# A change to a kernel

A Trainium2 kernel in raw Bass. Each change is traced through the code before it is run; then its result is given, and at the end why.

## The inputs

From the reference program:

~~~python
D_MODEL = 1024
BATCH = 1
SEQ = 256
DEPTH = 2
MEM_LEN = 256
Q_BLOCK = 128
RMS_EPS = 1e-6
SSM_WIDTH = D_MODEL // 2
SSM_GROUP = 16
SSM_GROUPS = SSM_WIDTH // SSM_GROUP
SSM_STATE = 64
SB_HEADS = 8
SB_HEAD_DIM = 64
SB_WIDTH = SB_HEADS * SB_HEAD_DIM
DA_HEADS = 4
DA_QK_DIM = 64
DA_V_DIM = 2 * DA_QK_DIM
DA_QK_WIDTH = DA_HEADS * 2 * DA_QK_DIM
DA_WIDTH = DA_HEADS * DA_V_DIM
ROT_DIM = DA_QK_DIM // 4
ROPE_THETA = 500000.0
N_BRANCH = 3
BRANCH_WIDTH = 512
XA_HEADS = 4
XA_HEAD_DIM = 128
XA_WIDTH = XA_HEADS * XA_HEAD_DIM
MLP_HIDDEN = 4 * D_MODEL
IN_SPLITS = (SSM_WIDTH, SB_WIDTH, SB_WIDTH, SB_WIDTH, DA_QK_WIDTH, DA_QK_WIDTH, DA_WIDTH, N_BRANCH * D_MODEL)
N_IN = sum(IN_SPLITS)
kernel_name = 'hybrid_s5_stickbreak_diffattn_gated'
~~~

The reference program's inputs, by name, type and shape:

~~~text
x: float32 [1, 256, 1024]
mem: float32 [1, 256, 1024]
positions: int32 [1, 256]
norm_mix: float32 [2, 1024]
w_in: float32 [2, 1024, 6656]
ssm_lam_re: float32 [2, 32, 64]
ssm_lam_im: float32 [2, 32, 64]
ssm_log_dt: float32 [2, 32]
ssm_b_re: float32 [2, 32, 64, 16]
ssm_b_im: float32 [2, 32, 64, 16]
ssm_c_re: float32 [2, 32, 16, 64]
ssm_c_im: float32 [2, 32, 16, 64]
ssm_d: float32 [2, 512]
ssm_w_glu: float32 [2, 512, 1024]
diff_lambda: float32 [2, 4, 64]
diff_subln: float32 [2, 128]
w_branch: float32 [2, 3, 512, 1024]
w_out: float32 [2, 1024, 1024]
norm_cross: float32 [2, 1024]
norm_mem: float32 [2, 1024]
w_xq: float32 [2, 1024, 512]
w_xkv: float32 [2, 1024, 1024]
w_xo: float32 [2, 512, 1024]
norm_mlp: float32 [2, 1024]
w_up: float32 [2, 1024, 4096]
w_down: float32 [2, 4096, 1024]
norm_final: float32 [1024]
~~~

## The kernel

This version passes the check below. Parts that the changes do not touch are left out, as marked.

~~~python
import math
from contextlib import ExitStack
import numpy as np
import concourse.bass as bass
from concourse import mybir
ALU = mybir.AluOpType
ACT = mybir.ActivationFunctionType
AX = mybir.AxisListType
F32 = mybir.dt.float32
F32R = mybir.dt.float32r
I32 = mybir.dt.int32
P = 128
DEPTH, D, T = 2, 1024, 256
NT = T // P
KD = D // P
BW = 512
KB = BW // P
HIDDEN = 4 * D
SB_HEADS, HD = 8, 64
DA_HEADS = 4
XA_HEADS = 4
ROT, ROT_HALF = 16, 8
ROPE_THETA = 500000.0
RMS_EPS = 1e-6
GROUPS, GC, STATES = 32, 16, 64
STILES = GROUPS * STATES // P
SSM_STEPS = STILES // 2
BIG, NEG = 3.0e38, -1.0e30
TWO_PI = 2 * math.pi
PI_HI = float(np.float32(6.28125))
PI_MID = float(np.float32(TWO_PI - 6.28125))
PI_LO = float(np.float32(TWO_PI - 6.28125 - float(np.float32(TWO_PI - 6.28125))))
PI_SAFE = float(np.nextafter(np.float32(math.pi), np.float32(0)))
ROUND = 1.5 * 2.0 ** 23
CW = 1024
LO, HI = 10, 6
AHEAD = HI // 2
def pool_cols(u):
    return 512 if u == 0 else 64 if 3 <= u < 10 else 384
R_MIX, R_CROSS, R_MEM, R_MLP, R_D, R_SUBLN, R_LRE, R_LIM, R_DT, R_END = 0, 8, 16, 24, 32, 36, 37, 53, 96, 112
def plan():
    units, name = [], {}
    def add(key, *u):
        name[key] = len(units)
        units.append(u)
    def wide(key, mat, kind, c0, n=2):
        for i in range(n):
            if kind == "T":
                add((key, i), mat, "T", KD, 256, 0, c0 + 256 * i)
            else:
                add((key, i), mat, "N", 4, 512, 4 * (i % 2), c0 + 512 * (i // 2))
    wide("u", "w_in", "T", 0)
    wide("sq", "w_in", "T", 512)
    wide("sk", "w_in", "T", 1024)
    wide("sv", "w_in", "N", 1536)
    wide("dq", "w_in", "N", 2048)
    wide("dk", "w_in", "N", 2560)
    wide("dv", "w_in", "N", 3072)
    for n in (1, 2, 0):
        wide(("gate", n), "w_in", "T", 3584 + D * n, 4)
    add(("glu", 1), "ssm_w_glu", "T", KB, 512, 0, 512)
    add(("glu", 0), "ssm_w_glu", "T", KB, 512, 0, 0)
    for cb in range(2):
        for n in (1, 2, 0):
            add(("branch", cb, n), ("w_branch", n), "T", KB, 512, 0, 512 * cb)
    wide("wout", "w_out", "N", 0, 4)
    wide("xk", "w_xkv", "T", 0)
    wide("xq", "w_xq", "T", 0)
    wide("xv", "w_xkv", "N", BW)
    for cb in range(2):
        add(("xo", cb), "w_xo", "N", 4, 512, 0, 512 * cb)
    def up(g):
        for i in range(2):
            add(("up", g, i), "w_up", "T", KD, 256, 0, 512 * g + 256 * i)
    def down(g):
        for cb in range(2):
            add(("down", g, cb), "w_down", "N", 4, 512, 4 * g, 512 * cb)
    groups = HIDDEN // 512
    up(0)
    for g in range(1, groups):
        up(g)
        down(g - 1)
    down(groups - 1)
    return units, name
UNITS, AT_UNIT = plan()
NU = len(UNITS)
NC = 2 * NU
def side_stages():
    side = {u: [] for u in range(-1, NU)}
    def after(u, *stage):
        side[u].append(stage)
    after(-1, "spread")
    after(-1, "turn_x", "mix", 0)
    after(-1, "turn_x", "mix", 1)
    after(-1, "params")
    after(-1, "stats", "mix", 0)
    after(-1, "stats", "mix", 1)
    after(-1, "norm", "mix")
    after(0, "ssm_angle")
    after(1, "ssm_f")
    for k in range(8):
        after(2 + k // 2, "ssm_pow", k)
    after(6, "ssm_rot0")
    after(2, "ssm_ct")
    after(3, "ssm_b")
    after(5, "ssm_bt")
    for h in range(SB_HEADS):
        after(6 + h, "sb_s", h)
        after(7 + h, "sb_u", h)
        after(8 + h, "sb_p", h)
    after(10, "rope", 0)
    after(15, "turn", 0)
    after(12, "rope", 1)
    after(15, "turn", 1)
    for i in range(SSM_STEPS):
        after(7 + 2 * i, "ssm_in", i)
        after(8 + 2 * i, "ssm_rot", i)
        after(min(10 + 2 * i, 23), "ssm_out", i)
    after(23, "gelu")
    for j in range(2 * DA_HEADS):
        after(16 + j, "da_s", j)
        after(17 + j, "da_t", j)
        after(18 + j, "da_p", j)
    after(21, "da_c", 0)
    after(22, "da_n", 0)
    after(25, "da_o", 0)
    after(25, "da_c", 1)
    after(25, "da_n", 1)
    after(27, "da_o", 1)
    after(33, "memg")
    after(AT_UNIT["wout", 1], "stats", "cross", 0)
    after(AT_UNIT["wout", 3], "stats", "cross", 1)
    after(AT_UNIT["wout", 3], "turn_x", "cross", 0)
    after(AT_UNIT["xk", 0], "turn_x", "cross", 1)
    after(AT_UNIT["xk", 0], "norm", "cross")
    xq = AT_UNIT["xq", 0]
    for h in range(XA_HEADS):
        after(xq + h // 2, "xa_s", h)
        after(xq + 1 + h // 2, "xa_t", h)
    for h in range(XA_HEADS):
        after(xq + h // 2, "xa_w", h)
    for h in range(XA_HEADS):
        after(xq + 3, "xa_p", h)
    after(AT_UNIT["xo", 0], "stats", "mlp", 0)
    after(AT_UNIT["xo", 1], "turn_x", "mlp", 0)
    after(AT_UNIT["xo", 1], "turn_x", "mlp", 1)
    after(AT_UNIT["xo", 1], "stats", "mlp", 1)
    after(AT_UNIT["xo", 1], "norm", "mlp")
    return side
SIDE = side_stages()
ACT_PREP_EARLY = set(range(0, 16)) | set(range(AT_UNIT["up", 0, 0], NU))
DVE_PREP_EARLY = set(range(0, 5)) | set(range(AT_UNIT["up", 0, 0], NU))
ACT_EVAC_LAST = set(range(17, 23))
PREP_BEFORE_EVAC = set(range(AT_UNIT["up", 0, 0], NU))
_RANK = {"da_o": -1, "da_t": 1, "sb_p": 0, "da_p": 0, "sb_u": 1, "sb_s": 2, "da_s": 2, "da_c": 3, "da_n": 3,
         "ssm_in": 4, "ssm_rot": 5, "ssm_out": 6}
for _u in range(7, 27):
    SIDE[_u].sort(key=lambda s: _RANK.get(s[0], 7))
def unit_banks(key):
    if key[0] in ("u", "sq", "sk", "xk", "xq") or isinstance(key[0], tuple):
        return ["T0", "T1"][key[1] % 2:][:1]
    if key[0] in ("sv", "dq", "dk", "dv", "xv"):
        return ["T0", "T1"]
    if key[0] == "glu":
        return ["T0", "T1"] if key[1] else ["A0", "A1"]
    if key[0] == "branch":
        return {1: ["T0", "T1"], 2: ["A0", "A1"], 0: ["A2", "A3"]}[key[2]]
    if key[0] == "wout":
        return ["A0", "A1"] if key[1] < 2 else ["A2", "A3"]
    if key[0] == "xo":
        return ["A2", "A3"] if key[1] == 0 else ["A0", "A1"]
    if key[0] == "up":
        return ["T0", "T1"][key[2]:][:1]
    return ["A0", "A1"] if key[2] == 0 else ["A2", "A3"]
def opens(key):
    if key[0] in ("sv", "dq", "dk", "dv", "xv"):
        return key[1] == 0
    if key[0] == "wout":
        return key[1] % 2 == 0
    if key[0] == "down":
        return key[1] == 0
    return True
def closes(key):
    if key[0] in ("sv", "dq", "dk", "dv", "xv"):
        return key[1] == 1
    if key[0] == "wout":
        return key[1] % 2 == 1
    if key[0] == "down":
        return key[1] == HIDDEN // 512 - 1
    return True
TURN_BANKS = ["X0", "X1", "A2", "A3"]
def stage_banks(s):
    return {
        "params": ["T0"], "norm": ["A1"], "ssm_bt": ["A0", "A1"], "ssm_ct": ["A2", "A3"],
        "sb_s": ["X0"], "sb_u": ["X1"], "turn": ["X0", "X1"], "ssm_in": ["A0", "A1"],
        "da_s": ["X0", "X1"], "da_t": ["X1"], "da_o": ["X1"],
    }.get(s[0]) or (
        TURN_BANKS[2 * s[2]:2 * s[2] + 2] if s[0] == "turn_x" else
        ["A3"] if s[0] == "sb_p" and s[1] % 2 == 0 else
        ["A2"] if s[0] == "ssm_out" and s[1] % 2 == 0 else
        ["A3"] if s[0] == "da_p" and s[1] % 4 == 0 else
        [["X0", "A0", "A1", "A2"][s[1]]] if s[0] == "xa_s" else
        [["X1", "X0"][s[1] % 2]] if s[0] == "xa_t" else
        [["A0", "A1", "A3", "A2"][s[1]]] if s[0] == "xa_p" else [])
KEYS = [None] * NU
for _k, _i in AT_UNIT.items():
    KEYS[_i] = _k
BANKS = ["A0", "A1", "A2", "A3", "T0", "T1", "X0", "X1"]
USES = {b: [] for b in BANKS}
for _u in range(-1, NU):
    if _u >= 0 and opens(KEYS[_u]):
        for _b in unit_banks(KEYS[_u]):
            USES[_b].append(KEYS[_u] if KEYS[_u][0] != "down" else ("down",))
    for _s in SIDE[_u]:
        for _b in stage_banks(_s):
            USES[_b].append(_s)
OWN_SIGNAL = ("ssm_out", "sb_p", "da_p")
FULLS = {b: [k for k in USES[b] if not (k in AT_UNIT or k == ("down",) or k[0] in OWN_SIGNAL)] for b in BANKS}
class Signal:
    def __init__(self, ctx, nc, name, per_layer, credit=0, step=1):
        self.sem = ctx.enter_context(nc.semaphore(name))
        self.name, self.per_layer, self.credit, self.step, self.made = name, per_layer, credit, step, 0
    def value(self, layer, n):
        return layer * (self.per_layer * self.step) + (n * self.step + self.credit)
class Steps:
    def __init__(self, order, layer=None):
        self.order, self.n, self.last, self.layer = order, 0, None, layer
    def mid(self):
        self.n += 1
        self.last = (self.order, self.n)
        return self.order, 1
    def sig(self, signal, n=None):
        signal.made += 1
        n = signal.made - self.layer * signal.per_layer if n is None else n
        self.last = (signal.sem, signal.value(self.layer, n))
        return signal.sem, 1
    def mark(self, milestones):
        milestones.n += 1
        self.last = (milestones.order, milestones.n)
        return milestones.order, 1
    def at(self, signal, n):
        return signal.sem, signal.value(self.layer, n)
    def mine(self):
        return self.last
def hybrid_trunk(nc, a, out):
    with ExitStack() as ctx:
        def sb(name, shape, dt=F32):
            return ctx.enter_context(nc.sbuf_tensor("s_" + name, shape, dt))
        def sem(name):
            return ctx.enter_context(nc.semaphore(name))
        def signal(name, per_layer, credit=0, step=1):
            s = Signal(ctx, nc, name, per_layer, credit, step)
            signals.append(s)
            return s
        signals = []
        ring = -(-nc.sbuf_base // 32) * 32
        w_lo = [sb(f"w_lo{i}", [P, CW], F32R) for i in range(LO)]
        raw = [nc.alloc_sbuf_tensor_at(f"s_raw{i}", [P, CW], F32, offset=ring + 4 * CW * i) for i in range(LO)]
        w_hi = [sb(f"w_hi{i}", [P, CW], F32R) for i in range(HI)]
        x = sb("x", [P, NT, D])
        memT = sb("memT", [P, KD, T])
        hT_hi, hT_lo = sb("hT_hi", [P, KD, T], F32R), sb("hT_lo", [P, KD, T], F32R)
        bT_hi, bT_lo = sb("bT_hi", [P, 12, T], F32R), sb("bT_lo", [P, 12, T], F32R)
        gates = sb("gates", [P, 16, T])
        qk = sb("qk", [P, KD, T])
        uT = sb("uT", [P, KB, T])
        vN = sb("vN", [P, NT, BW])
        gates0 = [vN[:, :, :].rearrange("p t (k n) -> p (t k) n", n=T), qk[:, 4:8, :]]
        dT = qk
        dv = sb("dv", [P, NT, BW])
        bt = sb("bt", [P, 2, 4, P])
        ct = sb("ct", [P, 2, 4, P])
        pw1 = sb("pw1", [P, 2, STILES, 16])
        pw16 = sb("pw16", [P, 2, STILES, 16])
        rot = sb("rot", [P, 2, 2, 512])
        v_re_im = sb("v_re_im", [P, 2, 512])
        s_re_im = sb("s_re_im", [P, 2, 512])
        tmp = sb("tmp", [P, 2, 512])
        ptmp = sb("ptmp", [P, 512])
        att = sb("att", [P, 2560])
        masks = sb("masks", [P, 3 * P])
        mask_s = masks[:, 0:2 * P]
        mask_n = masks[:, P:3 * P]
        tri = sb("tri", [P, P])
        ones = sb("ones", [P, P])
        ident = sb("ident", [P, P])
        gmask = sb("gmask", [P, P])
        gmaskT = sb("gmaskT", [P, P])
        prm = sb("prm", [P, P])
        ldt = sb("ldt", [P, 2])
        eps = sb("eps", [P, 2])
        col = sb("col", [P, R_END])
        small = sb("small", [P, 24, STILES])
        stat = sb("stat", [P, 64])
        rope = sb("rope", [P, 2, NT, ROT_HALF])
        lam_all = sb("lam_all", [P, 2, DEPTH])
        lam = sb("lam", [P, 2])
        h_buf = gates[:, 0:8, :]
        xn = gates[:, 0:8, :].rearrange("p (t k) n -> p t (k n)", t=NT)
        dN = [gates[:, 8 + 4 * i:12 + 4 * i, :].rearrange("p (t k) n -> p t (k n)", t=NT) for i in range(2)]
        bN = gates[:, 0:4, :].rearrange("p (r k) n -> p r (k n)", r=2)
        cN = gates[:, 4:8, :].rearrange("p (r k) n -> p r (k n)", r=2)
        b_raw = s_re_im[:, :, 0:256]
        sg = s_re_im[:, :, :].rearrange("p r (k n) -> p (r k) n", n=T)
        z_b = [att[:, 768 * i:768 * i + 384] for i in range(2)]
        nl_b = [att[:, 768 * i + 384:768 * i + 768] for i in range(2)]
        p_b = [att[:, 1536 + 512 * i:2048 + 512 * i].rearrange("p (c n) -> p c n", c=2) for i in range(2)]
        pT_b = [att[:, 1024 + 256 * i:1280 + 256 * i] for i in range(2)]
        o_b = att[:, 512:1024]
        squares = [att[:, 2048:2560], ptmp[:, :]]
        e_b = [rot[:, h // 2, h % 2, :].rearrange("p (t n) -> p t n", t=NT) for h in range(XA_HEADS)]
        def merged(cb):
            return (bT_hi[:, 0:4, :], bT_lo[:, 0:4, :]) if cb == 0 else (hT_hi[:, 4:8, :], hT_lo[:, 4:8, :])
        def macc(cb, j):
            return rot[:, cb, j, :]
        eT_b = [att[:, 512 * i:512 * i + 512].rearrange("p (m n) -> p m n", m=2) for i in range(XA_HEADS)]
        r_b = [att[:, 512 * i:512 * i + 512] for i in range(2)]
        q_b = [att[:, 1024 + 512 * i:1536 + 512 * i] for i in range(2)]
        bank = {b: ctx.enter_context(nc.psum_tensor("p_" + b, [P, 512], F32)) for b in BANKS}
        full = {b: signal(f"{b}_full", len(FULLS[b])) for b in BANKS}
        free = {b: signal(f"{b}_free", len(USES[b]), credit=1) for b in BANKS}
        raw_landed = [sem(f"raw_landed{i}") for i in range(LO)]
        hi_made = signal("w_hi_made", NC)
        lo_made = signal("w_lo_made", NC)
        lo_made_pool = signal("w_lo_made_pool", sum(2 * (pool_cols(u) > 0) for u in range(NU)))
        chunk_done = signal("chunk_done", NC)
        prm_landed = signal("prm_landed", 9, step=16)
        mat_landed = signal("mat_landed", 6, step=16)
        prm_spread = signal("prm_spread", 1)
        prm_read = signal("prm_read", 1, credit=1)
        norm_r0 = signal("norm_r0", 3)
        norm_ss = signal("norm_ss", 3 * NT * 2)
        diag_ready = signal("diag_ready", 3 * NT)
        norm_hi = signal("norm_hi", 3 * KD)
        h_ready = signal("h_ready", 3 * KD // 2)
        dt_ready, lam_dt = signal("dt_ready", 1), signal("lam_dt", 1)
        decay_ready, angle_ready = signal("decay_ready", 1), signal("angle_ready", 1)
        cs_ready, b_ready = signal("cs_ready", 1), signal("b_ready", 1)
        rot_ready = signal("rot_ready", SSM_STEPS)
        rot_used = signal("rot_used", SSM_STEPS, credit=2)
        s_ready = signal("s_ready", SSM_STEPS)
        v_ready = signal("v_ready", SSM_STEPS)
        s_im_ready = signal("s_im_ready", SSM_STEPS)
        s_used = signal("s_used", SSM_STEPS, credit=1)
        gelu_hi, gelu_ready = signal("gelu_hi", KB), signal("gelu_ready", KB)
        rope_done = signal("rope_done", 2)
        ln_ready, nl_ready = signal("ln_ready", SB_HEADS), signal("nl_ready", SB_HEADS)
        w_ready, sbp_done = signal("w_ready", SB_HEADS), signal("sbp_done", SB_HEADS)
        sb_hi = signal("sb_hi", SB_HEADS // 2)
        NJ = NT * DA_HEADS
        dmax_ready, dexp_ready = signal("dmax_ready", NJ), signal("dexp_ready", NJ)
        dw_ready, dap_done = signal("dw_ready", NJ), signal("dap_done", NJ)
        oss_ready, o_r0, on_ready = signal("oss_ready", NT), signal("o_r0", NT), signal("on_ready", NT)
        da_hi = signal("da_hi", NT)
        glu_hi, glu_ready = signal("glu_hi", 2), signal("glu_ready", 2)
        gate_ready = signal("gate_ready", 4)
        mg_made, mg_hi, mg_ready = signal("mg_made", 4), signal("mg_hi", 4), signal("mg_ready", 4)
        mem_hi, mem_ready = signal("mem_hi", KD), signal("mem_ready", KD)
        xmax_ready, xw_ready = signal("xmax_ready", XA_HEADS), signal("xw_ready", XA_HEADS)
        xo_hi = signal("xo_hi", XA_HEADS)
        NUP = 2 * (HIDDEN // 512)
        sq_made, hid_hi, hid_ready = signal("sq_made", NUP), signal("hid_hi", NUP), signal("hid_ready", NUP)
        act_order, dve_order, pool_order = sem("act_order"), sem("dve_order"), sem("pool_order")
        x_landed, mem_landed = sem("x_landed"), sem("mem_landed")
        pos_landed, lam_landed = sem("pos_landed"), sem("lam_landed")
        sp_held = sem("sp_held")
        nf_landed, stored = sem("nf_landed"), sem("stored")
        consts_made = sem("consts_made")
        pre_pe, pre_act, pre_dve = sem("pre_pe"), sem("pre_act"), sem("pre_dve")
        end_act, end_dve = sem("end_act"), sem("end_dve")
        def full_at(b, stage):
            return full[b], FULLS[b].index(stage) + 1
        def before(b, use):
            return free[b], USES[b].index(use)
        def freed(b, use):
            return free[b], USES[b].index(use) + 1
        def chunk_src(g):
            l, c = divmod(g, NC)
            mat, kind, kt, cols, k0, c0 = UNITS[c // 2]
            m = a["w_branch"][l, mat[1]] if isinstance(mat, tuple) else a[mat][l]
            k0 += kt // 2 * (c % 2)
            return m.rearrange("(k p) n -> p k n", p=P)[:, k0:k0 + kt // 2, c0:c0 + cols]
        def wslot(tile, u):
            return tile.rearrange("p (k n) -> p k n", k=UNITS[u][2] // 2)
        def pooled(u):
            return sum(2 * (pool_cols(i) > 0) for i in range(u + 1))
        def f32(ap):
            return ap.bitcast(F32)
        gain_row = {"mix": R_MIX, "cross": R_CROSS, "mlp": R_MLP}
        NORMS = ["mix", "cross", "mlp"]
        SS, R0, VV, TT, RSTD = (stat[:, 2 * i:2 * i + 2] for i in range(5))
        SS1, SS0V = stat[:, 36:38], stat[:, 38:40]
        r_row = tmp[:, 1, 0:T]
        dg = [tmp[:, 0, t * P:t * P + P] for t in range(NT)]
        DNB = [stat[:, 10 + 2 * i:12 + 2 * i] for i in range(2)]
        DMX = stat[:, 14:16]
        DRS = [stat[:, 16 + 2 * i:18 + 2 * i] for i in range(2)]
        DRR, DR2 = stat[:, 20:22], stat[:, 22:23]
        XRS = [stat[:, 24 + 2 * i:26 + 2 * i] for i in range(XA_HEADS)]
        XNB = [stat[:, 32 + 2 * i:34 + 2 * i] for i in range(XA_HEADS)]
        OSS, OR0, OVV, OTT, ORSTD = (stat[:, 40 + 4 * i:44 + 4 * i] for i in range(5))
        GSUB = stat[:, 60:61]
        XSCALE, DSCALE = float(P) ** -0.5, float(HD) ** -0.5
        DT, LD, TH, DECAY, KK, THR, THA, SIN, COS, LBR, LBI, DEN, T1, T2, FR, FI = (small[:, i, :] for i in range(16))
        ROPE_ANGLE = small[:, 23, :]
        def norm_input(which, half, t):
            if which == "mix":
                return free[f"A{2 * half + t}"], 0
            if which == "cross":
                return freed(f"A{2 * half + t}", ("wout", 2 * half))
            return freed(f"A{2 * (1 - half) + t}", ("xo", half))
        def x_part(t, key):
            cb = {"wout": lambda: key[1] // 2, "xo": lambda: key[1], "down": lambda: key[2]}[key[0]]()
            return x[:, t, 512 * cb:512 * cb + 512]
        def coming(l, u):
            if u < 0:
                return list(range(AHEAD)) if l == 0 else []
            n = l * NU + u + AHEAD
            return [n] if n < DEPTH * NU else []
        block = ctx.enter_context(nc.Block())
        @block.sync
        def _(sp):
            sp.dma_start(xn, a["mem"][0].rearrange("(t p) d -> p t d", p=P)).then_inc(mem_landed, 16)
            sp.dma_start(x[:, :, :], a["x"][0].rearrange("(t p) d -> p t d", p=P)).then_inc(x_landed, 16)
            sp.wait_ge(consts_made, 1)
            def load_chunk(g):
                if g >= LO:
                    sp.wait_ge(chunk_done.sem, g - LO + 1)
                sp.dma_start(wslot(raw[g % LO][:, :], g % NC // 2), chunk_src(g)).then_inc(raw_landed[g % LO], 16)
            def load(dst, src, landed):
                landed.made += 1
                sp.dma_start(dst, src).then_inc(landed.sem, 16)
            for l in range(DEPTH):
                st = Steps(None, l)
                for c in range(NC):
                    load_chunk(l * NC + c)
                    if c == 1:
                        sp.wait_ge(*st.at(prm_read, 0))
                        for r, name, rows in ((R_MIX, "norm_mix", KD), (R_CROSS, "norm_cross", KD),
                                              (R_MEM, "norm_mem", KD), (R_MLP, "norm_mlp", KD), (R_D, "ssm_d", KB),
                                              (R_SUBLN, "diff_subln", 1)):
                            load(prm[r:r + rows, :], a[name][l].rearrange("(r n) -> r n", n=P), prm_landed)
                        load(prm[R_LRE:R_LRE + 16, :], a["ssm_lam_re"][l].rearrange("(i g) s -> i (g s)", g=2),
                             prm_landed)
                        load(prm[R_LIM:R_LIM + 16, :], a["ssm_lam_im"][l].rearrange("(i g) s -> i (g s)", g=2),
                             prm_landed)
                        load(ldt[R_DT:R_DT + 16, :], a["ssm_log_dt"][l].rearrange("(i g) -> i g", g=2), prm_landed)
                    if c == 9:
                        sp.wait_ge(*st.at(h_ready, KD // 2))
                        for r, nm in enumerate(("ssm_b_re", "ssm_b_im")):
                            load(b_raw[:, r, :].rearrange("p (i c) -> p i c", c=GC),
                                 a[nm][l].rearrange("(i g) s c -> (g s) i c", g=2), mat_landed)
                        for r, nm in enumerate(("ssm_c_re", "ssm_c_im")):
                            for half in range(2):
                                load(cN[:, r, :].rearrange("p (k h s) -> p k h s", h=2, s=STATES)[:, :, half, :],
                                     a[nm][l].rearrange("(k g) c s -> (g c) k s", g=8), mat_landed)
            sp.wait_ge(chunk_done.sem, chunk_done.value(DEPTH - 1, 2 * AT_UNIT["up", 2, 0]))
            sp.dma_start(uT[:, :, :].rearrange("p k n -> p (k n)"), a["norm_final"].partition_broadcast(P))\
              .then_inc(nf_landed, 16)
            for t in range(NT):
                sp.wait_ge(end_dve, 7 + t)
                sp.dma_start(out[0].rearrange("(t p) d -> p t d", p=P)[:, t, :], xn[:, t, :]).then_inc(stored, 16)
            sp.wait_ge(stored, 16 * NT)
        @block.gpsimd
        def _(pool):
            for s in signals:
                if s.credit:
                    pool.sem_inc(s.sem, s.credit)
            cst = Steps(consts_made)
            nc.gpsimd.memset(prm[:, :], 0.0).then_inc(*cst.mid())
            nc.gpsimd.memset(ident[:, :], 0.0).then_inc(*cst.mid())
            nc.gpsimd.memset(tri[:, :], 1.0).then_inc(*cst.mid())
            nc.gpsimd.memset(ones[:, :], 1.0).then_inc(*cst.mid())
            nc.gpsimd.memset(masks[:, :], BIG).then_inc(*cst.mid())
            nc.gpsimd.memset(gmaskT[:, :], 0.0).then_inc(*cst.mid())
            pool.wait_ge(*cst.mine())
            nc.gpsimd.affine_select(out=ident[:, :], in_=ident[:, :], compare_op=ALU.not_equal, fill=1.0, base=0,
                                          pattern=[[-1, P]], channel_multiplier=1).then_inc(*cst.mid())
            nc.gpsimd.affine_select(out=tri[:, :], in_=tri[:, :], compare_op=ALU.is_ge, fill=0.0, base=0,
                                          pattern=[[-1, P]], channel_multiplier=1).then_inc(*cst.mid())
            nc.gpsimd.affine_select(out=mask_s[:, 0:P], in_=mask_s[:, 0:P], compare_op=ALU.is_ge,
                                          fill=NEG, base=-1, pattern=[[1, P]], channel_multiplier=-1)\
                                              .then_inc(*cst.mid())
            nc.gpsimd.affine_select(out=mask_n[:, P:T], in_=mask_n[:, P:T], compare_op=ALU.is_ge, fill=NEG,
                                          base=0, pattern=[[-1, P]], channel_multiplier=1).then_inc(*cst.mid())
            for half in range(2):
                pool.wait_ge(*cst.mine())
                nc.gpsimd.memset(gmaskT[64 * half:64 * half + 64, :].rearrange(
                    "p (g h c) -> p g h c", h=2, c=GC)[:, :, half, :], 1.0).then_inc(*cst.mid())
            pool.wait_ge(*cst.mine())
            for l in range(DEPTH):
                st = Steps(pool_order, l)
                pool.sem_clear(pool_order)
                def tt(o, i0, i1, op=ALU.mult):
                    return nc.gpsimd.tensor_tensor(o, i0, i1, op)
                def prep(u):
                    c = CW - pool_cols(u % NU)
                    for g in (2 * u, 2 * u + 1):
                        if c < CW:
                            pool.wait_ge(hi_made.sem, g + 1)
                            tt(w_lo[g % LO][:, c:], raw[g % LO][:, c:], f32(w_hi[g % HI][:, c:]), ALU.subtract).then_inc(*st.sig(lo_made_pool))
                cur = [small[:, 16:18, :], small[:, 18:20, :]]
                def power(k):
                    table, n = (pw1 if k < 4 else pw16), 1 << (k % 4)
                    if k == 0:
                        pool.wait_ge(*st.at(cs_ready, 1))
                        tt(cur[0][:, 0, :], COS, ones[:, 0:STILES]).then_inc(*st.mid())
                        tt(cur[0][:, 1, :], SIN, ones[:, 0:STILES]).then_inc(*st.mid())
                        for tb in (pw1, pw16):
                            nc.gpsimd.memset(tb[:, 0, :, 0:1], 1.0).then_inc(*st.mid())
                            nc.gpsimd.memset(tb[:, 1, :, 0:1], 0.0).then_inc(*st.mid())
                        pool.wait_ge(*st.mine())
                    c = cur[k % 2]
                    cr = c[:, 0, :].unsqueeze(2).broadcast_to([P, STILES, n])
                    ci = c[:, 1, :].unsqueeze(2).broadcast_to([P, STILES, n])
                    er, ei = table[:, 0, :, 0:n], table[:, 1, :, 0:n]
                    def part(i):
                        return ptmp[:, 128 * i:128 * i + STILES * n].rearrange("p (s n) -> p s n", n=n)
                    tt(part(0), er, cr).then_inc(*st.mid())
                    tt(part(1), ei, ci).then_inc(*st.mid())
                    tt(part(2), er, ci).then_inc(*st.mid())
                    tt(part(3), ei, cr).then_inc(*st.mid())
                    sq = [small[:, 20 + i, :] for i in range(3)]
                    if k < 7:
                        tt(sq[0], c[:, 0, :], c[:, 0, :]).then_inc(*st.mid())
                        tt(sq[1], c[:, 1, :], c[:, 1, :]).then_inc(*st.mid())
                        tt(sq[2], c[:, 0, :], c[:, 1, :]).then_inc(*st.mid())
                    pool.wait_ge(*st.mine())
                    tt(table[:, 0, :, n:2 * n], part(0), part(1), ALU.subtract).then_inc(*st.mid())
                    tt(table[:, 1, :, n:2 * n], part(2), part(3), ALU.add).then_inc(*st.mid())
                    if k < 7:
                        nxt = cur[(k + 1) % 2]
                        tt(nxt[:, 0, :], sq[0], sq[1], ALU.subtract).then_inc(*st.mid())
                        tt(nxt[:, 1, :], sq[2], sq[2], ALU.add).then_inc(*st.mid())
                    pool.wait_ge(*st.mine())
                def rotations(i):
                    pool.wait_ge(*st.at(rot_used, i - 1))
                    ar, ai = (pw16[:, r, 2 * i:2 * i + 2, :].unsqueeze(3).broadcast_to([P, 2, 16, 16]) for r in (0, 1))
                    br, bi = (pw1[:, r, 2 * i:2 * i + 2, :].unsqueeze(2).broadcast_to([P, 2, 16, 16]) for r in (0, 1))
                    o = [rot[:, i % 2, r, :].rearrange("p (s a b) -> p s a b", a=16, b=16) for r in (0, 1)]
                    pt = ptmp[:, :].rearrange("p (s a b) -> p s a b", a=16, b=16)
                    tt(o[0], ar, br).then_inc(*st.mid())
                    tt(pt, ai, bi).then_inc(*st.mid())
                    pool.wait_ge(*st.mine())
                    tt(o[0], o[0], pt, ALU.subtract).then_inc(*st.mid())
                    tt(o[1], ar, bi).then_inc(*st.mid())
                    pool.wait_ge(*st.mine())
                    tt(pt, ai, br).then_inc(*st.mid())
                    pool.wait_ge(*st.mine())
                    tt(o[1], o[1], pt, ALU.add).then_inc(*st.sig(rot_ready))
                def states_im(i):
                    cs, sn = rot[:, i % 2, 0, :], rot[:, i % 2, 1, :]
                    pool.wait_ge(*st.at(s_used, i))
                    pool.wait_ge(*st.at(v_ready, i + 1))
                    tt(s_re_im[:, 1, :], v_re_im[:, 0, :], sn).then_inc(*st.mid())
                    tt(ptmp[:, :], v_re_im[:, 1, :], cs).then_inc(*st.mid())
                    pool.wait_ge(*st.mine())
                    tt(s_re_im[:, 1, :], s_re_im[:, 1, :], ptmp[:, :], ALU.add).then_inc(*st.sig(s_im_ready))
                def rotate(w):
                    key = ("dq", "dk")[w]
                    pool.wait_ge(*st.at(*freed("T0", (key, 0))))
                    pool.wait_ge(*st.at(*freed("T1", (key, 0))))
                    v = dN[w].rearrange("p t (c d) -> p t c d", d=HD)
                    t1, t2 = v[:, :, :, 0:ROT_HALF], v[:, :, :, ROT_HALF:ROT]
                    cs = [rope[:, i, :, :].unsqueeze(2).broadcast_to([P, NT, 8, ROT_HALF]) for i in (0, 1)]
                    h = [ptmp[:, 128 * i:128 * i + 128].rearrange("p (t c d) -> p t c d", t=NT, c=8) for i in (0, 1)]
                    tt(h[0], t2, cs[1]).then_inc(*st.mid())
                    tt(h[1], t1, cs[1]).then_inc(*st.mid())
                    pool.wait_ge(*st.mine())
                    tt(t1, t1, cs[0]).then_inc(*st.mid())
                    tt(t2, t2, cs[0]).then_inc(*st.mid())
                    pool.wait_ge(*st.mine())
                    tt(t1, t1, h[0], ALU.subtract).then_inc(*st.mid())
                    tt(t2, t2, h[1], ALU.add).then_inc(*st.sig(rope_done))
                for u in range(-1, NU):
                    for n in coming(l, u):
                        prep(n)
                    for s in SIDE[u]:
                        if st.last:
                            pool.wait_ge(*st.mine())
                        if s[0] == "ssm_pow":
                            power(s[1])
                        elif s[0] == "ssm_rot0":
                            rotations(0)
                        elif s[0] == "ssm_in" and s[1] + 1 < SSM_STEPS:
                            rotations(s[1] + 1)
                        elif s[0] == "ssm_rot":
                            states_im(s[1])
                        elif s[0] == "rope":
                            rotate(s[1])
                pool.wait_ge(*st.mine())
        @block.scalar
        def _(act):
            def fn(o, i, f=ACT.Copy, **kw):
                return nc.scalar.activation(o, i, f, **kw)
            ast = Steps(pre_act)
            act.dma_start(att[:, 0:512], a["diff_lambda"].rearrange("l k n -> (l k n)").partition_broadcast(P))\
               .then_inc(lam_landed, 16)
            act.dma_start(stat[:, 62:64].bitcast(I32), a["positions"][0].rearrange("(t p) -> p t", p=P),
                          allow_slow_non_contiguous=True).then_inc(pos_landed, 16)
            act.preload_act_table_set("natural_log_exp_and_others")
            act.wait_ge(pre_dve, 1)
            act.wait_ge(mem_landed, 16)
            for t in range(NT):
                fn(memT[:, 4 * t:4 * t + 4, :].rearrange("p k n -> p (k n)"), xn[:, t, :], ACT.Square,
                        accum_out=SS[:, t:t + 1]).then_inc(*ast.mid())
                act.wait_ge(*ast.mine())
            fn(R0, SS, ACT.Ln, scale=1.0 / D, bias=eps[:, 0:1]).then_inc(*ast.mid())
            act.wait_ge(*ast.mine())
            fn(R0, R0, ACT.Exp, scale=-0.5).then_inc(*ast.mid())
            act.wait_ge(*ast.mine())
            act.wait_ge(pre_dve, 2)
            fn(stat[:, 28:32], stat[:, 24:28], ACT.Exp).then_inc(*ast.mid())
            act.wait_ge(*ast.mine())
            act.wait_ge(x_landed, 16)
            act.wait_ge(pre_dve, 4)
            for l in range(DEPTH):
                st = Steps(act_order, l)
                act.sem_clear(act_order)
                act.preload_act_table_set("natural_log_exp_and_others")
                def prep(u):
                    for g in (2 * u, 2 * u + 1):
                        act.wait_ge(raw_landed[g % LO], 16 * (g // LO + 1))
                        if g >= HI:
                            act.wait_ge(chunk_done.sem, g - HI + 1)
                        fn(w_hi[g % HI][:, :], raw[g % LO][:, :]).then_inc(*st.sig(hi_made, g + 1 - l * NC))
                def stats(which, half):
                    for t in range(NT):
# ... lines 629 to 643 left out
                def norm(which):
                    if which == "mix":
                        act.wait_ge(*st.at(*freed("T0", ("params",))))
                    g = gain_row[which]
                    for j, b in enumerate(TURN_BANKS):
                        act.wait_ge(*st.at(*freed(b, ("turn_x", which, j // 2))))
                        for k in (2 * j, 2 * j + 1):
                            fn(hT_hi[:, k, :], h_buf[:, k, :], ACT.Identity,
                               scale=col[:, g + k:g + k + 1]).then_inc(*st.sig(norm_hi))
                def ssm_angle():
                    fn(DT, col[:, R_DT:R_DT + 16], ACT.Exp).then_inc(*st.sig(dt_ready))
                    act.wait_ge(*st.at(lam_dt, 1))
                    fn(DECAY, LD, ACT.Exp).then_inc(*st.sig(decay_ready))
                def ssm_cos():
                    act.wait_ge(*st.at(angle_ready, 1))
                    fn(THA, THR, ACT.Abs).then_inc(*st.mid())
                    fn(SIN, THR, ACT.Sin).then_inc(*st.mid())
                    act.wait_ge(*st.mine())
                    fn(COS, THA, ACT.Sin, scale=-1.0, bias=eps[:, 1:2]).then_inc(*st.sig(cs_ready))
                    rp = [rope[:, i, :, :].rearrange("p t j -> p (t j)") for i in (0, 1)]
                    fn(rp[0], ROPE_ANGLE, ACT.Abs).then_inc(*st.mid())
                    fn(rp[1], ROPE_ANGLE, ACT.Sin).then_inc(*st.mid())
                    act.wait_ge(*st.mine())
                    fn(rp[0], rp[0], ACT.Sin, scale=-1.0, bias=eps[:, 1:2]).then_inc(*st.mid())
                    act.preload_act_table_set("natural_log_exp_and_others")
                def evac(u):
# ... lines 670 to 674 left out
                    def take(o, bk, use, f=ACT.Copy, **kw):
                        act.wait_ge(*st.at(chunk_done, 2 * u + 2))
                        fn(o, bank[bk][:, :], f, **kw).then_inc(*st.sig(*freed(bk, use)))
                    def flat(o):
                        return o.rearrange("p k n -> p (k n)")
# ... lines 680 to 712 left out
                    elif kind == "up":
# ... lines 714 to 718 left out
                        if g >= 2:
                            act.wait_ge(*st.at(chunk_done, 2 * AT_UNIT["down", g - 2, 1] + 2))
                        k0 = 4 * (g % 2) + 2 * i
                        fn(flat(bT_hi[:, k0:k0 + 2, :]), q_b[i]).then_inc(*st.sig(hid_hi))
                def stage(s):
# ... lines 724 to 757 left out
                    elif kind == "memg":
                        act.wait_ge(*st.at(chunk_done, 2 * AT_UNIT["branch", 1, 0] + 2))
                        for k in range(KD):
                            fn(bT_hi[:, 4 + k, :], memT[:, k, :], ACT.Identity,
# ... lines 762 to 837 left out
            for half in range(2):
                for t in range(NT):
                    b = f"A{2 * half + t}"
                    act.wait_ge(free[b].sem, free[b].value(DEPTH, 0))
                    if half:
                        act.wait_ge(end_act, 1 + t)
# ... lines 844 to 854 left out
        def _(dve):
            V = nc.vector
            def newton(c, r0, ss, n, v, t, r):
                V.tensor_scalar(v, ss, 1.0 / n, RMS_EPS, ALU.mult, ALU.add).then_inc(*c.mid())
                V.tensor_tensor(t, r0, r0, ALU.mult).then_inc(*c.mid())
                dve.wait_ge(*c.mine())
                V.tensor_tensor(t, t, v, ALU.mult).then_inc(*c.mid())
                dve.wait_ge(*c.mine())
                V.tensor_scalar(t, t, -0.5, 1.5, ALU.mult, ALU.add).then_inc(*c.mid())
                dve.wait_ge(*c.mine())
                V.tensor_tensor(r, r0, t, ALU.mult).then_inc(*c.mid())
                dve.wait_ge(*c.mine())
# ... lines 867 to 930 left out
            for l in range(DEPTH):
                st = Steps(dve_order, l)
                dve.sem_clear(dve_order)
                def tt(o, i0, i1, op=ALU.mult):
                    return V.tensor_tensor(o, i0, i1, op)
                def flat(o):
                    return o.rearrange("p k n -> p (k n)")
                def prep(u):
                    c = CW - pool_cols(u % NU)
                    for g in (2 * u, 2 * u + 1):
                        dve.wait_ge(hi_made.sem, g + 1)
                        tt(w_lo[g % LO][:, 0:c], raw[g % LO][:, 0:c], f32(w_hi[g % HI][:, 0:c]), ALU.subtract).then_inc(*st.sig(lo_made, g + 1 - l * NC))
                def spread():
                    dve.wait_ge(*st.at(prm_landed, 9))
                    V.tensor_copy(prm[R_DT:R_DT + 16, :].rearrange("p (g s) -> p g s", g=2),
                                         ldt[R_DT:R_DT + 16, :].unsqueeze(2).broadcast_to([16, 2, STATES]))\
                                             .then_inc(*st.sig(prm_spread))
                def params():
                    dve.wait_ge(*st.at(*full_at("T0", ("params",))))
                    V.tensor_copy(col[:, :], bank["T0"][:, 0:R_END]).then_inc(*st.sig(*freed("T0", ("params",))))
                    dve.wait_ge(*st.mine())
                    V.tensor_copy(lam[:, :], lam_all[:, :, bass.ds(l, 1)].rearrange("p a b -> p (a b)"))\
                        .then_inc(*st.mid())
                    dve.wait_ge(*st.mine())
                    tt(GSUB, col[:, R_SUBLN:R_SUBLN + 1], lam[:, 1:2]).then_inc(*st.sig(prm_read))
# ... lines 956 to 990 left out
                def ssm_angle():
                    lre, lim = col[:, R_LRE:R_LRE + 16], col[:, R_LIM:R_LIM + 16]
                    dve.wait_ge(*st.at(dt_ready, 1))
                    tt(LD, lre, DT).then_inc(*st.mid())
                    tt(TH, lim, DT).then_inc(*st.sig(lam_dt))
                    dve.wait_ge(*st.mine())
                    reduce_angle(st, TH, KK, THR)
                    V.tensor_scalar(THR, THR, PI_SAFE, -PI_SAFE, ALU.min, ALU.max).then_inc(*st.sig(angle_ready))
# ... lines 999 to 1025 left out
                    def bb(i):
                        return b_raw[:, i, :].rearrange("p (i c) -> p i c", c=GC)
                    def prod(i):
                        return tmp[:, i, 0:256].rearrange("p (i c) -> p i c", c=GC)
                    def dup(t3):
                        return t3.unsqueeze(2).broadcast_to([P, STILES, 2, GC])
# ... lines 1032 to 1040 left out
                def ssm_bt():
                    for r, b in enumerate(("A0", "A1")):
                        dve.wait_ge(*st.at(*full_at(b, ("ssm_bt",))))
                        tt(bt[:, r, :, :], bank[b][:, :].rearrange("p (k n) -> p k n", n=P),
                                  gmask[:, :].unsqueeze(1).broadcast_to([P, 4, P]))\
                                      .then_inc(*st.sig(*freed(b, ("ssm_bt",))))
                def ssm_ct():
                    for r, b in enumerate(("A2", "A3")):
                        dve.wait_ge(*st.at(*full_at(b, ("ssm_ct",))))
                        for k in range(4):
                            ins = V.scalar_tensor_tensor(out=ct[:, r, k, :], in0=bank[b][:, k * P:k * P + P],
                                                         scalar=(-1.0 if r else 1.0), in1=gmaskT[:, :],
                                                         op0=ALU.mult, op1=ALU.mult)
                            ins.then_inc(*st.sig(*freed(b, ("ssm_ct",)))) if k == 3 else ins.then_inc(*st.mid())
# ... lines 1055 to 1077 left out
                def ssm_rot(i):
                    cs, sn = rot[:, i % 2, 0, :], rot[:, i % 2, 1, :]
                    dve.wait_ge(*st.at(s_used, i))
                    dve.wait_ge(*st.mine())
                    tt(s_re_im[:, 0, :], v_re_im[:, 0, :], cs).then_inc(*st.mid())
                    tt(tmp[:, 0, :], v_re_im[:, 1, :], sn).then_inc(*st.sig(rot_used))
                    dve.wait_ge(*st.mine())
                    tt(s_re_im[:, 0, :], s_re_im[:, 0, :], tmp[:, 0, :], ALU.subtract).then_inc(*st.sig(s_ready))
                def residual(key, banks):
                    dve.wait_ge(*st.at(chunk_done, 2 * AT_UNIT[key] + 2))
                    for t, b in enumerate(banks):
                        use = ("down",) if key[0] == "down" else ("wout", key[1] - 1) if key[0] == "wout" else key
                        tt(x_part(t, key), x_part(t, key), bank[b][:, :], ALU.add).then_inc(*st.sig(*freed(b, use)))
                def evac(u):
# ... lines 1092 to 1096 left out
                    def take(o, bk, use):
                        dve.wait_ge(*st.at(chunk_done, 2 * u + 2))
                        V.tensor_copy(o, bank[bk][:, :]).then_inc(*st.sig(*freed(bk, use)))
                    if kind == "u":
# ... lines 1101 to 1103 left out
                    elif key == ("glu", 0):
                        dve.wait_ge(*st.at(chunk_done, 2 * u + 2))
                        for j, bk in enumerate(b):
                            dve.wait_ge(*st.at(*freed(["T0", "T1"][j], ("glu", 1))))
# ... lines 1108 to 1114 left out
                    elif kind == "branch":
                        cb, n = key[1:]
                        dve.wait_ge(*st.at(chunk_done, 2 * u + 2))
                        dve.wait_ge(*st.at(gate_ready, {1: 1, 2: 2, 0: 3 + cb}[n]))
                        for j, bk in enumerate(b):
# ... lines 1120 to 1329 left out
        def _(pe):
            mm = nc.tensor.matmul
            def turn(o, i, n=P):
                return nc.tensor.transpose(o, i, ident[0:n, 0:n])
            pe.wait_ge(consts_made, 12)
            turn(bank["A0"][:, 0:P], gmaskT[:, :]).then_inc(pre_pe, 1)
            def turn_rows(b, j, src):
                for k in (0, 1):
                    for t in range(NT):
                        c = (2 * j + k) * P
                        ins = turn(bank[b][:, k * T + t * P:k * T + t * P + P], src[:, t, c:c + P])
                return ins
# ... lines 1342 to 1350 left out
            for l in range(DEPTH):
                st = Steps(None, l)
                def three(o, lhi, llo, rhi, rlo, first, last, **kw):
                    mm(o, lhi, rhi, start=first, stop=False, **kw)
                    mm(o, lhi, rlo, start=False, stop=False, **kw)
                    return mm(o, llo, rhi, start=False, stop=last, **kw)
# ... lines 1357 to 1393 left out
                def unit(u):
# ... lines 1395 to 1404 left out
                    for half in range(2):
                        g = l * NC + 2 * u + half
                        pe.wait_ge(hi_made.sem, g + 1)
                        pe.wait_ge(lo_made.sem, g + 1)
                        if pool_cols(u):
                            pe.wait_ge(*st.at(lo_made_pool, pooled(u) - 1 + half))
                        wh, wl = wslot(w_hi[g % HI][:, :], u), wslot(w_lo[g % LO][:, :], u)
                        if kind == "T":
                            order = [(k, ft) for ft in range(cols // P) for k in range(kt // 2)]
# ... lines 1414 to 1424 left out
                        else:
                            for t in range(NT):
                                for k in range(kt // 2):
                                    ks = s0 + half * (kt // 2) + k
                                    c = slice(t * P, t * P + P)
                                    ins = three(bank[banks[t]][:, :], hi[:, ks, c], lo[:, ks, c], wh[:, k, :],
                                                wl[:, k, :], opens(key) and half == 0 and k == 0,
                                                closes(key) and half == 1 and k == kt // 2 - 1)
                        ins.then_inc(*st.sig(chunk_done))
                def stage(s):
                    kind = s[0]
# ... lines 1436 to 1600 left out
_INS = ["x", "mem", "positions", "norm_mix", "w_in", "ssm_lam_re", "ssm_lam_im", "ssm_log_dt", "ssm_b_re", "ssm_b_im",
        "ssm_c_re", "ssm_c_im", "ssm_d", "ssm_w_glu", "diff_lambda", "diff_subln", "w_branch", "w_out", "norm_cross",
        "norm_mem", "w_xq", "w_xkv", "w_xo", "norm_mlp", "w_up", "w_down", "norm_final"]
def kernel(**inputs):
# ... lines 1605 to 1609 left out
    for name in _INS:
        v = _np.ascontiguousarray(inputs[name])
        arrays[f"in_{name}"] = v
        args[name] = nc.dram_tensor(f"in_{name}", v.shape, mybir.dt.from_np(v.dtype), kind="ExternalInput").ap()
    out = nc.dram_tensor("out_0", (1, T, D), F32, kind="ExternalOutput").ap()
# ... lines 1615 to 1618 left out
~~~

## The check

Each version is built for the chip and then run in the instruction-level simulator with its race detector on. The run must end, and the outputs must be finite and agree with the reference within bounds. A version can fail by a data race, a semaphore race, a deadlock, NaN or inf, wrong values, a read of memory that it has not written, or a refusal by the build. The simulator fills memory that was never written with NaN and refuses most reads of bytes that still belong to an earlier tile.

## Change 1, to the kernel above

~~~diff
--- before.py
+++ after.py
@@ -425,7 +425,7 @@
             sp.wait_ge(consts_made, 1)
             def load_chunk(g):
                 if g >= LO:
-                    sp.wait_ge(chunk_done.sem, g - LO + 1)
+                    pass
                 sp.dma_start(wslot(raw[g % LO][:, :], g % NC // 2), chunk_src(g)).then_inc(raw_landed[g % LO], 16)
             def load(dst, src, landed):
                 landed.made += 1
~~~

### Trace

1. There is one hunk, in `load_chunk(g)` on the SP queue. For `g >= LO` (LO = 10), `sp.wait_ge(chunk_done.sem, g - LO + 1)` becomes `pass`. It touches the DMA into `raw[g % LO]`, the semaphores `raw_landed[g % LO]`, and whatever shares the bytes of `raw`. No increment is removed. `chunk_done` is still waited on elsewhere.

2. Which bytes does the DMA write? `ring` is `nc.sbuf_base` rounded up to 32. `w_lo` is the first group of tensors allocated after it, each `[P, 1024]` of 4 bytes, so 4096 bytes per partition. `raw[i]` is placed at `ring + 4 * CW * i`, which is ring + 4096·i. Thus `raw[i]` covers the bytes of `w_lo[i]`. A load of chunk g therefore overwrites the raw weights of chunk g-10 and also the low part made from them in place by `tt(w_lo[...], raw[...], f32(w_hi[...]), ALU.subtract)`.

3. Who reads those bytes last? In `unit(u)` PE takes `wl = wslot(w_lo[g % LO][:, :], u)` and ends each half with `ins.then_inc(*st.sig(chunk_done))`. Chunk 0 raises `chunk_done` to 1, and chunk 1 raises it to 2. The old wait for g = 10 was `chunk_done >= 1`, exactly the end of the PE reads of `w_lo[0]`. For g = 11 it was 2. It protected slot reuse on every trip.

4. Do other SP waits supply the same order? Layer 0, first trips: c = 0 issues chunk 0. At c = 1 there is `st.at(prm_read, 0)`, value 0·1 + 0 + 1 = 1, met by the pool credit. Chunks 2 to 8 follow with no wait. c = 9 issues chunk 9, then waits `h_ready` at KD//2 = 4. After the six matrix loads, c = 10 issues chunk 10 into `raw[0]`. The only gate between chunk 0 and chunk 10 is `h_ready` 4.

5. Does `h_ready` 4 imply that PE is done with `w_lo[0]`? It marks the mix norm's hT complete, since KD//2 = 4 is one norm's share of `3 * KD // 2`. Unit 0 is `("u", 0)`, kind "T" with kt = 8, whose moving operand is that norm's output. Its second half, chunk 1, needs k = 4..7 of hT. So the last reads of `w_lo[1]` belong after the norm, while chunk 11's DMA into `raw[1]` is released by the same norm. Some lines of `norm` and `unit` are left out, but no printed line makes `h_ready` depend on `chunk_done`, and such a dependence would reverse the data flow.

6. Could the pool engine close it? Its prep of unit 0 reads `raw[0][:, 512:]` and writes `w_lo[0][:, 512:]`, as `pool_cols(0)` = 512. It signals `lo_made_pool`, which the printed SP code never waits on. So that access also lacks a printed order against chunk 10.

7. Middle trip: g = 20 goes to `raw[0]` directly behind g = 10, with no wait between them. Both DMAs write one slot. The Trainium skill's DMA page says two DMAs on one queue are not ordered in their writes, and that only the full completion semaphore orders them. Chunk 10 may not have been consumed at all: ACT must first pass `hi_made` work, which is held by `chunk_done >= g - HI + 1`, here 5. The same holds for chunks 16 and 6 in slot 6.

8. Semaphores: chunk 10 should take `raw_landed[0]` to 32 and chunk 20 to 48. ACT waits for chunk 10 with `16 * (10 // 10 + 1)` = 32. With both in flight, partial increments of chunk 20 can fill that count. This is a real semaphore race, but it needs later loads than the overwrite at chunks 10 and 11.

9. Last trips: in layer 1 the `prm_read` wait is for value 2 at c = 1, so it holds SP until layer 0's `params`, which lie in the past or near the start. `h_ready` at c = 9 needs 12 + 4 − 0 = value 16, so layer 0's whole chunk stream except what those gates hold has already run far ahead. Does anything hang? The removed line is a wait, and all increments remain, so no cycle is added.

10. Forecast: the first fault should be chunk 10 or 11 being written into the slot whose `raw`/`w_lo` bytes pool or PE still uses, with nothing ordering the two. It is structural and independent of timing for a race detector. The shared `raw_landed` counts come second, and wrong weights would follow if neither were reported.

Verdict before the run: it fails with a data race (chance of passing: 1 in 100).

### Result

The version failed with a data race.

~~~text
RaceCondition: Single-core race (core 0)
WRITE(s_raw0_49) without proper synchronization with prior op READ(s_w_lo0) which is PE instruction #41, but this WRITE is only synchronized with PE instructions through #38. The current op is SDMA packets on HWDGE queue of SP (qSPDynamicHW) engines 0,1,2,3,4,5,6,7,8,9,10,11,12,13,14,15 (#27 on engine 0).
Prior Instruction I-7139 :  PE Matmult out=[dt.float32@p_T0_set:[[512, 128], [1, 256]]] in=[dt.float32r@s_hT_hi_set:[[2048, 128], [1, 256]], dt.float32r@s_w_lo0_set:[[1024, 128], [1, 128]]] start_tensor_calc=False stop_tensor_calc=False tile_size=(128, 128) tile_position=(0, 0) 
Current Instruction I-92 :  SP DMACopy out=[dt.float32@s_raw0_49_set:[[1024, 128], [256, 4], [1, 256]]] in=[dt.float32@in_w_in_set+1280:[[6656, 128], [851968, 4], [1, 256]]] queue=qSPDynamicHW mode=Copy oob_is_err=True cce_op=AluOpType.bypass single_packet=False ant_dge_precooked=True  update:S[raw_landed0]+=16
~~~

## Why change 1 failed

Another version passed the same check. Against the failing version:

~~~diff
--- before.py
+++ after.py
@@ -36,7 +36,7 @@
 LO, HI = 10, 6
 AHEAD = HI // 2
 def pool_cols(u):
-    return 512 if u == 0 else 64 if 3 <= u < 10 else 384
+    return 0
 R_MIX, R_CROSS, R_MEM, R_MLP, R_D, R_SUBLN, R_LRE, R_LIM, R_DT, R_END = 0, 8, 16, 24, 32, 36, 37, 53, 96, 112
 def plan():
     units, name = [], {}
@@ -425,7 +425,7 @@
             sp.wait_ge(consts_made, 1)
             def load_chunk(g):
                 if g >= LO:
-                    pass
+                    sp.wait_ge(chunk_done.sem, g - LO + 1)
                 sp.dma_start(wslot(raw[g % LO][:, :], g % NC // 2), chunk_src(g)).then_inc(raw_landed[g % LO], 16)
             def load(dst, src, landed):
                 landed.made += 1
~~~

The removed wait was the only order between PE's use of a slot and the next load into it. `raw[i]` is placed at `ring + 4 * CW * i`, the same bytes as `w_lo[i]`. The write at source offset 1280 is the first half of unit `("sk", 1)`, unit 5, so it is chunk 10, into slot 10 % 10 = 0.

PE instruction #41 reads `s_w_lo0` into `p_T0` with `s_hT_hi`, which is chunk 0 of unit 0. The `h_ready` wait at `c == 9` likely accounts for the PE order the checker found, through #38. It marks the norm finished, not the unit's matmuls.

The restored `sp.wait_ge(chunk_done.sem, g - LO + 1)` asks for 1 at chunk 10, raised on chunk 0's last matmul. PE itself waits for `hi_made`, `lo_made` and, where columns go to Pool, `lo_made_pool`, so the readers on ACT, DVE and Pool are covered too. This cures the fault. The other hunk, `pool_cols` returning 0, only moves Pool's columns to DVE; it puts no order between PE's read of `w_lo[0]` and the load of chunk 10. The kernel at the top, with its old `pool_cols` and the wait in place, passes as well.

The deciding rule comes from the code, shared bytes without a wait, and from the message. A chip would be harmed: after `c == 9` SP has no wait left in that layer, so loads stream over unconsumed slots, and the DMA skill page says that only a completion wait orders such DMAs. The chip case is not run.

The trace in hindsight. The forecast was right. Steps 2 to 5 decided it, and the message shows the very pair, chunk 10 against PE's read of `w_lo[0]`.

Step 4 is false in "The only gate between chunk 0 and chunk 10 is `h_ready` 4": the `prm_read` wait at `c == 1` also lies between. Its value 1 is met by the credit, so it orders no PE work.

Step 7 is false in "The same holds for chunks 16 and 6": the `h_ready` wait at `c == 9` stands between those two, though it does not show chunk 6 consumed.

Step 5 leaned on left-out lines of `norm` and `unit`; the message settles that doubt. The Pool overlap of step 6 and the `raw_landed` race of step 8 were not run as failures. The passing version has neither: chunk 20 waits for `chunk_done` 11.

To carry over. When a wait before a DMA into a rotating buffer is removed, work out which other tensors share those bytes by explicit offset, and check whether any remaining wait on the issuing queue follows their last reader rather than merely an earlier stage.
